# A change to a kernel

A Trainium2 kernel in Tile. Each change is traced through the code before it is run; then its result is given, and at the end why.

## The inputs

From the reference program:

~~~python
D_MODEL = 1024
BATCH = 1
SEQ = 512
DEPTH = 2
GRID_W = 64
CTX_LEN = 256
D_FF = 4 * D_MODEL
D_MIX = D_MODEL
CHUNK = 64
Q_BLOCK = 128
EPS = 1e-6
ROPE_THETA = 10000.0
GLA_H = 8
GLA_DK = D_MIX // (4 * GLA_H)
GLA_DV = D_MIX // (2 * GLA_H)
GLA_LR = 16
GLA_TAU = 16.0
ATT_H = 8
ATT_KV = 2
ATT_HD = D_MIX // (2 * ATT_H)
ML_H = 8
ML_HD = D_MIX // (2 * ML_H)
ML_D = ML_H * ML_HD
CONV_W = 3
RET_H = 8
RET_HD = D_MIX // (2 * RET_H)
RET_D = RET_H * RET_HD
AB_SIZES = (GLA_H * GLA_DK, GLA_H * GLA_DK, GLA_H * GLA_DV, GLA_H * GLA_DV, GLA_LR, GLA_LR, ATT_H * ATT_HD, ATT_KV * ATT_HD, ATT_KV * ATT_HD)
AB_IN = sum(AB_SIZES)
CD_SIZES = (ML_D, ML_D, RET_D, RET_D, RET_D, RET_D)
CD_IN = sum(CD_SIZES)
N_EVEN = (DEPTH + 1) // 2
N_ODD = DEPTH // 2
kernel_name = 'hybrid_gla_gqa_mlstm_retention_dit'
_drawn_inputs = setup_inputs
def setup_inputs(seed: int = 0) -> dict:
    key = jax.random.key(seed)
    ks = iter(jax.random.split(key, 32))
    def nrm(shape, s):
        return jax.random.normal(next(ks), shape, jnp.float32) * s
    f_bias = jnp.linspace(3.0, 6.0, ML_H, dtype=jnp.float32)
    ret_logit = jnp.log(2.0 ** (5.0 + jnp.arange(RET_H, dtype=jnp.float32)) - 1.0)
    return {
        'x': nrm((BATCH, SEQ, D_MODEL), 1.0),
        'c': nrm((BATCH, D_MODEL), 1.0),
        'ctx': nrm((BATCH, CTX_LEN, D_MODEL), 1.0),
        'c_ctx': nrm((D_MODEL,), 1.0),
        'ada_w': nrm((DEPTH, D_MODEL, 6 * D_MODEL), D_MODEL ** -0.5),
        'ada_b': nrm((DEPTH, 6 * D_MODEL), 0.02),
        'norm_g': 1.0 + nrm((DEPTH, 4, D_MODEL), 0.05),
        'w_out': nrm((DEPTH, D_MIX, D_MODEL), D_MIX ** -0.5),
        'mlp_w1': nrm((DEPTH, D_MODEL, D_FF), D_MODEL ** -0.5),
        'mlp_w2': nrm((DEPTH, D_FF, D_MODEL), D_FF ** -0.5),
        'ab_w_in': nrm((N_EVEN, D_MODEL, AB_IN), D_MODEL ** -0.5),
        'gla_w_gate': nrm((N_EVEN, 2, GLA_LR, GLA_H * GLA_DK), GLA_LR ** -0.5),
        'gla_b_gate': nrm((N_EVEN, 2, GLA_H * GLA_DK), 0.02),
        'gla_norm_g': 1.0 + nrm((N_EVEN, GLA_DV), 0.05),
        'att_qk_norm_g': 1.0 + nrm((N_EVEN, 2, ATT_HD), 0.05),
        'cd_w_in': nrm((N_ODD, D_MODEL, CD_IN), D_MODEL ** -0.5),
        'ml_conv_w': nrm((N_ODD, CONV_W, ML_D), CONV_W ** -0.5),
        'ml_conv_b': nrm((N_ODD, ML_D), 0.02),
        'ml_w_qkv': nrm((N_ODD, 3, ML_H, ML_HD, ML_HD), ML_HD ** -0.5),
        'ml_w_gate': nrm((N_ODD, 2, 3 * ML_D, 2 * ML_H), (3 * ML_D) ** -0.5),
        'ml_b_gate': jnp.concatenate([nrm((N_ODD, 2, ML_H), 0.1), f_bias + nrm((N_ODD, 2, ML_H), 0.1)], axis=-1),
        'ml_norm_g': 1.0 + nrm((N_ODD, ML_HD), 0.05),
        'ml_skip': 1.0 + nrm((N_ODD, ML_D), 0.05),
        'ret_decay_logit': ret_logit + nrm((N_ODD, 2, RET_H), 0.1),
        'ret_norm_g': 1.0 + nrm((N_ODD, RET_HD), 0.05),
    }
def setup_inputs(seed=0):
    import zlib
    import numpy as np
    out = dict(_drawn_inputs(seed))
    spreads = {}
    factors = {'gla_b_gate': 7.603,
     'att_qk_norm_g': 8.0,
     'ml_conv_b': 3.916,
     'ml_norm_g': 30.167,
     'ml_skip': 31.104,
     'ret_norm_g': 23.725,
     'gla_norm_g': 3.093}
    for name, (base, spread) in spreads.items():
        noise = np.random.default_rng([zlib.crc32(name.encode()), seed]).standard_normal(out[name].shape)
        drawn = base * np.exp(spread * noise) if base else spread * noise
        out[name] = jnp.asarray(drawn.astype(out[name].dtype))
    for name, factor in factors.items():
        out[name] = (out[name] * factor).astype(out[name].dtype)
    return out
~~~

## The kernel

This version passes the check below. Parts that the changes do not touch are left out, as marked.

~~~python
from contextlib import ExitStack, contextmanager
import numpy as np
import concourse.bass as bass
import concourse.tile as tile
from concourse import mybir
F32 = mybir.dt.float32
F32R = mybir.dt.float32r
I32 = mybir.dt.int32
AF = mybir.ActivationFunctionType
ALU = mybir.AluOpType
AX = mybir.AxisListType
PSUM = bass.MemoryType.PSUM
DRAM = bass.MemoryType.DRAM
D = 1024
NT = 6
TOK = 768
# ... lines 17 to 19 left out
def _consts():
    f = np.float32
    p = np.arange(128)
    same = (p[:, None] // 64) == (p[None, :] // 64)
    cols = {}
# ... lines 25 to 30 left out
        cols[k] = cols[k] / 16.0
    indf = np.zeros((128, 6, 11))
    indb = np.zeros((128, 6, 11))
    for c in range(12):
        t, cc = divmod(c, 2)
        sf, sb = gla_slot(c)
        if sf is not None:
            indf[64 * cc:64 * cc + 64, t, sf] = 1 / 16.0
        if sb is not None:
            indb[64 * cc:64 * cc + 64, t, sb] = 1 / 16.0
    cols["indf"] = indf.reshape(128, 66)
    cols["indb"] = indb.reshape(128, 66)
    j = p[:, None] % 64
    i = np.arange(64)[None, :]
# ... lines 45 to 55 stand in the diff
    cols["wgm"] = np.concatenate([(q == 0) | (q == 2) | (p[:, None] == 96), (q == 1) | (p[:, None] == 97)], 1) * 1.0
    n = np.arange(512)
    inv = 10000.0 ** (-np.arange(0, 32, 2, dtype=f) / f(32))
    ar = (n // 64)[:, None].astype(f) * inv.astype(f)
    ac = (n % 64)[:, None].astype(f) * inv.astype(f)
    cos = np.concatenate([np.cos(ar), np.cos(ar), np.cos(ac), np.cos(ac)], 1)
    sin = np.concatenate([-np.sin(ar), np.sin(ar), -np.sin(ac), np.sin(ac)], 1)
    cols["cos"] = cos.reshape(4, 128, 64).transpose(1, 0, 2).reshape(128, 256)
    cols["sin"] = sin.reshape(4, 128, 64).transpose(1, 0, 2).reshape(128, 256)
    k = np.arange(128)
    cols["df"] = np.maximum(k[None, :] - p[:, None], 0)
# ... lines 67 to 81 left out
def gla_slot(c):
    sf = c if c <= 10 else None
    if c < 4:
        sb = 7 + c
    else:
        sb = c - 5 if c >= 5 else None
    return sf, sb
def tile_slot(t):
    sf = t if t <= 4 else None
    if t < 2:
        sb = 3 + t
    else:
# ... lines 94 to 100 stand in the diff
_L1R_CONST = ["df", "db", "md", "rexp"]
_CORDER = _P_CONST + _L0_CONST + _ROPE + ["rsel"] + _L1M_CONST + _L1S_CONST + _L1R_CONST
def const_array():
    c = _consts()
    return np.ascontiguousarray(np.concatenate([c[k] for k in _CORDER], 1))
# ... lines 106 to 111 left out
    return off, o
PLAN = {
    "start": "tttttt",
    "gla": "GGGqGlGaaGlGqaaGGaGllaaaGqaaaGaGlGlaGqGaaa",
    "att": "QQSSSSQSSSfSVSfSSSVSfSSSVfQSSSVSSVSSSVfQfVSSVSfVSVQSSVSVSVfVSVSSVSVSSVSVSVMSVSMVSVSVSSVSVSVMVVVVVVVM",
# ... lines 117 to 122 stand in the diff
        self.tc, self.nc, self.a, self.out = tc, tc.nc, a, out
        self.n = 0
        self.coff, self.cn = const_offsets()
    def T(self, pool, shape, dt=F32, tag=None, bufs=None):
        self.n += 1
        kw = {}
        if bufs:
            kw["bufs"] = bufs
        nm = f"x{self.n}"
        return pool.tile(shape, dt, name=nm, tag=tag or nm, **kw)
    @contextmanager
    def pool(self, name, side=None, space=None, bufs=1):
# ... lines 135 to 147 left out
    def pa(self):
        return self.T(self.ps, [128, 1024], F32, tag="A", bufs=2)
    def pb(self):
        return self.T(self.ps, [128, 512], F32, tag="B", bufs=2)
    def pm(self):
        return self.T(self.ps, [128, 512], F32, tag="M", bufs=1)
    def po(self):
        return self.T(self.ps, [128, 512], F32, tag="O", bufs=1)
# ... lines 156 to 158 left out
    def big(self, pool, dt=F32, n=TOK):
        return self.T(pool, [128, 4 * n], dt, tag="big", bufs=4).rearrange("p (k n) -> p k n", k=4)
    def split(self, hi, lo, src):
        self.nc.scalar.copy(hi, src)
        self.nc.vector.tensor_tensor(out=lo, in0=src, in1=hi.bitcast(F32), op=ALU.subtract)
    def rstd(self, ss, w, n):
        nc = self.nc
        st = lambda: self.T(self.cst, [128, 16], F32, tag="st", bufs=16)[:, :w]
# ... lines 167 to 188 left out
    def ada_setup(self):
        nc = self.nc
        cc = self.T(self.cst, [16, 128])
# ... lines 192 to 199 left out
        ps = self.pb()
        nc.tensor.transpose(ps[:, :16], t, self.C["ident"][:16, :16])
        nc.vector.tensor_copy(self.sT[:, :, 0:2], ps[:, :16].rearrange("p (j k) -> p k j", j=2))
        self.mod = {}
    def ada_steps(self, layer, parts, ps):
        nc = self.nc
        W = self.a["ada_w"][layer]
        c0, nw = parts[0] * 1024, len(parts)
        n = 256 * nw
        for k in range(8):
            rs = []
            for h in range(nw):
                raw = self.T(self.w1, [128, 1024], F32, tag="raw", bufs=3)
# ... lines 213 to 220 left out
    def ada_finish(self, layer, parts, ps, n, rows):
        nc = self.nc
        raw = self.T(self.w1, [128, 1024], F32, tag="raw", bufs=3)
        bt, gm = raw[:, :n], raw[:, n:2 * n]
        nc.gpsimd.memset(bt, 0.0)
        nc.gpsimd.memset(gm, 1.0)
        cut = lambda ap: ap.rearrange("(g n) -> g n", n=n)
        off = 0.0
        for i, part in enumerate(parts):
            gain = {1: 0, 2: 1, 4: 2, 5: 3}.get(part)
            for r in rows[i]:
                nc.sync.dma_start(out=bt[r, :], in_=cut(self.a["ada_b"][layer, part * 1024:(part + 1) * 1024]))
                if gain is not None:
                    nc.sync.dma_start(out=gm[r, :], in_=cut(self.a["norm_g"][layer, gain]))
            off = 1.0 if part in (1, 4) else 0.0
        assert len(parts) == 1 or not any(p in (1, 4) for p in parts)
        nc.vector.tensor_tensor(out=bt, in0=bt, in1=ps, op=ALU.add)
# ... lines 238 to 253 stand in the diff
                                  in_=W[kk * 256:(kk + 1) * 256, c0 + x * 512:c0 + (x + 1) * 512].rearrange("(k p) n -> p k n", p=128))
# ... lines 255 to 270 stand in the diff
        j = 0 if stream == "lat" else 1
        self.nc.sync.dma_start(out=t, in_=md[j:j + 1, o:o + 1024].to_broadcast([128, 1024]))
        return t
    def startup(self, uT):
        nc = self.nc
        W = self.a["ada_w"][0]
        with self.pool("p0") as pp:
            rows = self.T(pp, [24, 128])
            nc.sync.dma_start(out=rows[0:16, :], in_=self.a["ada_b"][0, 0:2048].rearrange("(r p) -> r p", p=128))
            nc.sync.dma_start(out=rows[16:24, :], in_=self.a["norm_g"][0, 0].rearrange("(r p) -> r p", p=128))
            pt = self.pb()
# ... lines 282 to 285 left out
            w, md = {}, {}
            def tokens(t):
                xt = self.T(pp, [128, 1024], F32, tag="xt", bufs=5)
                nc.sync.dma_start(out=xt, in_=self.x_in(t))
                ss = self.T(self.cst, [128, 1], F32, tag="ss", bufs=8)
# ... lines 291 to 299 left out
            def shifts(d):
                raw = self.T(pp, [128, 8, 2, 128], F32, tag="ad", bufs=3)
# ... lines 302 to 311 left out
                pc = self.pb()
# ... lines 313 to 318 left out
            def modulate(d):
# ... lines 320 to 323 left out
                hi, lo = uT[0][d // 4][:, d % 4], uT[1][d // 4][:, d % 4]
# ... lines 325 to 336 left out
            acc = [a0[:, :512], a0[:, 512:], a1[:, :512], a1[:, 512:], self.pm(), self.po()]
# ... lines 338 to 343 left out
    def prep(self, xt, gs, sh, un, uT, col):
        nc = self.nc
        ss = self.T(self.cst, [128, 1], F32, tag="ss", bufs=8)
# ... lines 347 to 356 left out
    def post(self, y, xt, gg, jk):
        nc = self.nc
        ss = self.T(self.cst, [128, 1], F32, tag="ss", bufs=8)
# ... lines 360 to 363 left out
    def post_halves(self, ss, xt, yg, out=None):
# ... lines 365 to 373 left out
    def w_split(self, pool, n, dmas, tags=("wh", "wl"), into=None):
        raw = self.T(self.w1, [128, 1024], F32, tag="raw", bufs=3)
        dmas(raw)
        hi, lo = into or [self.T(pool, [128, 1024], F32R, tag=t) for t in tags]
        self.split(hi[:, :n], lo[:, :n], raw[:, :n])
        return hi, lo
    def w_unit(self, W, segs, kk, into=None):
        n = sum(w for _, w in segs)
        def dm(raw):
            o = 0
            for c0, w in segs:
                dst = raw[:, :2 * n].rearrange("p (k n) -> p k n", k=2)[:, :, o:o + w]
                self.nc.sync.dma_start(out=dst, in_=W[kk * 256:(kk + 1) * 256, c0:c0 + w].rearrange("(k p) n -> p k n", p=128))
                o += w
        hi, lo = self.w_split(self.w1, 2 * n, dm, into=into)
# ... lines 389 to 399 stand in the diff
    def proj_steps(self, W, segs, uT, tiles, evac, both=False, w=None):
        n = sum(w for _, w in segs)
        w = w or self.w_cols(W, segs)
        for t in tiles:
            ps = (self.pmo if both else self.pm)()
            for k in range(8):
                st = [uT[i][k // 4][:, k % 4, t * 128:(t + 1) * 128] for i in range(2)]
                self.mm3(ps[:, :n], st, w[k], k == 0, k == 7)
            evac(t, ps)
            yield
    def proj_ch(self, *args, **kw):
        for _ in self.proj_ch_steps(*args, **kw):
            pass
    def proj_ch_steps(self, W, c0, uT, lo_tok, evac, both=True):
        w = self.w_cols(W, [(c0, 512)])
        spans = [(0, 512), (512, 768)] if lo_tok == 0 else [(256, 768)]
        for fs in ((0, 1), (2, 3)):
            ps = {}
            for s0, s1 in spans:
                for f in fs:
                    if f not in ps:
                        ps[f] = self.pa() if lo_tok == 0 else self.pmo() if both else self.pm()
                    for k in range(8):
                        st = [w[k][i][:, f * 128:(f + 1) * 128] for i in range(2)]
                        mv = [uT[i][k // 4][:, k % 4, s0:s1] for i in range(2)]
# ... lines 425 to 432 left out
    def w_out_unit(self, layer, k, xw=None, into=None):
# ... lines 434 to 443 left out
    def out_proj(self, layer, ws, yT, src, dst, uT, rest, xw, tiles, tc0, shared=0):
        nc = self.nc
        W = self.a["w_out"][layer]
# ... lines 447 to 450 left out
        def proj(t):
            ps = self.pa()
            c = t * 128 - tc0
            for n in range(2):
                for k in range(8):
                    st = [yT(i, k)[:, c:c + 128] for i in range(2)]
                    mv = [ws[k][i][:, n * 512:(n + 1) * 512] for i in range(2)]
# ... lines 458 to 460 left out
        for t in tiles:
            stream = "ctx" if t < 2 else "lat"
            if stream != cur:
# ... lines 464 to 466 left out
                sh = self.bcast(rest, layer, 3, stream, *tag("sh", 1))
# ... lines 468 to 472 left out
            self.post(pss.pop(t), xt, gg, un)
            nc.sync.dma_start(out=dst(t), in_=xt)
            self.prep(xt, gs, sh, un, uT, t * 128 - tc0)
    def mlp(self, layer, uT, n, hp, hpool, yacc, xw, spans, done, side=iter(())):
# ... lines 477 to 483 stand in the diff
            return self.w_split(self.w1, 1024, lambda raw: nc.sync.dma_start(out=raw, in_=W2[f * 128:(f + 1) * 128, :]))
        def matmuls(w1, ps, s0, s1):
            for k in range(8):
                st = [w1[i][:, k * 128:(k + 1) * 128] for i in range(2)]
                mv = [uT[i][k // 4][:, k % 4, s0:s1] for i in range(2)]
                for p, c0, c1 in ps:
                    if c0 <= s0 and s1 <= c1:
                        self.mm3(p[:, s0 - c0:s1 - c0], st, mv, k == 0, k == 7)
        def wide():
            return [(self.pa(), 0, n)]
# ... lines 494 to 500 stand in the diff
                    nc.scalar.activation(out=hT[0][:, f, c0:c1], in_=h[:, c0:c1], func=AF.Square)
            if f < 3:
                nc.scalar.activation(out=hT[0][:, f], in_=h, func=AF.Square)
            for p, c0, c1 in ps:
                nc.vector.tensor_tensor(out=h[:, c0:c1], in0=h[:, c0:c1], in1=p[:, :c1 - c0], op=ALU.mult)
                if f == 3:
# ... lines 507 to 539 stand in the diff
                        st = [hT[i][:, f, t * 128:(t + 1) * 128] for i in range(2)]
                        mv = [w2[f][i][:, m * 512:(m + 1) * 512] for i in range(2)]
                        self.mm3(ps, st, mv, f == 0, f == 3)
# ... lines 543 to 558 stand in the diff
        ss = self.T(self.cst, [128, 16], F32, tag="st", bufs=16)[:, :w]
        nc.vector.tensor_reduce(out=ss, in_=scr, axis=AX.X, op=ALU.add)
        r = self.rstd(ss, w, nd)
        nc.vector.tensor_tensor(out=out, in0=o, in1=r.unsqueeze(2).to_broadcast([128, w, nd]), op=ALU.mult)
        return r
    def gla(self, ga, gqk, gv, lr, done):
        nc, C = self.nc, self.C0
        mm = nc.tensor.matmul
# ... lines 567 to 580 stand in the diff
        nc.vector.tensor_scalar(out=lo, in0=lo, scalar1=C["wgm"][:, 1:2], scalar2=None, op0=ALU.mult)
        nc.vector.scalar_tensor_tensor(out=wgr, in0=wgr.bitcast(F32), scalar=C["wgm"][:, 0:1], in1=lo, op0=ALU.mult, op1=ALU.add)
        st = self.T(ga, [128, 6, 128], F32, tag="E", bufs=1)
        nc.gpsimd.memset(st[:, :, 96:128], 0.0)
        nc.gpsimd.memset(st[:, :, 96:98], 1.0)
        for g in range(2):
            nc.scalar.copy(st[:, :, 32 * g:32 * g + 32].bitcast(F32R), lr)
        nc.vector.tensor_tensor(out=st[:, :, 64:96], in0=lr, in1=st[:, :, 0:32], op=ALU.subtract)
        pt = self.pa()
        for t in range(6):
# ... lines 591 to 600 stand in the diff
                mm(pz[:, t * 128:(t + 1) * 128], lrT[:, t * 128:(t + 1) * 128], wgr[:, p * 128:(p + 1) * 128], start=True, stop=True)
            t1 = self.T(ga, [128, 768], F32, tag="t1", bufs=2)
            lg = self.T(ga, [128, 768], F32, tag="lg", bufs=1)
            nc.scalar.activation(out=t1, in_=pz[:, :768], func=AF.Abs)
# ... lines 605 to 619 stand in the diff
            pc = cum("trif", "trib")
# ... lines 621 to 644 stand in the diff
            nc.vector.tensor_tensor(out=dec, in0=dec, in1=C["greset"], op=ALU.mult)
            D0 = self.T(ga, [128, 768], F32, tag="t1", bufs=2)
            nc.scalar.copy(D0[:, :704].rearrange("p (e s) -> p e s", s=11), dec.unsqueeze(1).to_broadcast([128, 64, 11]))
            pu = self.pa()
# ... lines 649 to 687 stand in the diff
            for h in range(2):
                nc.vector.copy_predicated(As[:, h * 384:(h + 1) * 384].rearrange("p (t i) -> p t i", i=64),
                                          C["upper"].bitcast(I32).unsqueeze(1).to_broadcast([128, 6, 64]),
                                          pA[1][:, h].rearrange("p (t i) -> p t i", i=64))
            Av = As.rearrange("p (x i) -> p x i", i=64)
            nc.vector.tensor_tensor(out=Av, in0=Av, in1=C["diag2"].unsqueeze(1).to_broadcast([128, 12, 64]), op=ALU.mult)
            po = self.pa()
            for kind in range(2):
                for x in range(12):
                    t, h = divmod(x, 2)
                    for cc in range(2):
                        c = 2 * t + cc
                        R = slice(64 * cc, 64 * cc + 64)
                        o = po[R, x * 64:(x + 1) * 64]
# ... lines 702 to 709 stand in the diff
            self.norm_heads(ov, 12, t1.rearrange("p (x i) -> p x i", i=64), gqk[p].rearrange("p (x i) -> p x i", i=64))
            done(p)
            yield
    def rope(self, eng, x, w, cos, sin, t1, nt):
        xs = lambda ap: ap.rearrange("p t h (a b c) -> p t h a b c", a=2, b=2)
        x6, t6 = xs(x), xs(t1)
        s5 = sin.rearrange("p t (a b c) -> p t a b c", a=2, b=2)
        for t in range(nt):
# ... lines 718 to 789 left out
    def attention(self, at, qs_d, kst, av, yA, fill, gating):
        nc = self.nc
        mm = nc.tensor.matmul
# ... lines 793 to 801 left out
        st = lambda: self.T(self.cst, [128, 16], F32, tag="st", bufs=16)[:, :8]
        P, rs, qs, held = [[] for _ in range(6)], [st() for _ in range(6)], [], []
# ... lines 804 to 881 left out
    def layer0(self):
        nc, a = self.nc, self.a
        uT = self.new_uT(self.r1, TOK)
        acc = self.startup(uT)
        qs_d = self.T(self.dram, [TOK, 1024])
        on_d, sg_d = self.T(self.dram, [512, TOK]), self.T(self.dram, [TOK, 512])
        W = a["ab_w_in"][0]
# ... lines 889 to 964 left out
        ws = [self.w_out_unit(0, k) for k in range(5)]
# ... lines 966 to 985 left out
                def done(t, m, y, ss):
                    stream = "ctx" if t < 2 else "lat"
                    if not mods:
                        self.next_u = self.new_uT(self.r2, TOK)
                        mods["ctx"] = [self.bcast(xw, l, part, "ctx", "xh", 3) for l, part in ((0, 5), (1, 1), (1, 0))]
                        big = self.T(self.r1, [128, 3072], F32, tag="big", bufs=4)
                        mods["lat"] = [self.bcast(None, l, part, "lat", None, tile=big[:, i * 1024:(i + 1) * 1024])
                                       for i, (l, part) in enumerate(((0, 5), (1, 1), (1, 0)))]
                    gg, gs, sh = mods[stream]
                    if m == 0:
                        cur[0:2] = [self.T(xw, [128, 1024], F32, tag=tag, bufs=3) for tag in ("xl", "xl" if t < 2 else "xh")]
                    xt, u = cur[0:2]
                    nc.vector.tensor_tensor(out=u[:, m * 512:(m + 1) * 512], in0=y, in1=gg[:, m * 512:(m + 1) * 512], op=ALU.mult)
                    if m == 0:
                        nc.sync.dma_start(out=xt, in_=self.xs1[t * 128:(t + 1) * 128, :])
                        return
                    for k in {0: (0,), 1: (1,), 3: (2,), 4: (3,)}.get(t, ()):
                        rv_weights(k)
                    self.post_halves(ss, xt, u, self.xs2[t * 128:(t + 1) * 128, :])
                    self.prep(xt, gs, sh, u, self.next_u, t * 128)
# ... lines 1006 to 1017 left out
    def spill_tok(self, c0, uT, tiles, dst, rope, both=True, w=None, pool=None):
# ... lines 1019 to 1028 left out
    def spill_ch(self, c0, uT, dst, both=True):
# ... lines 1030 to 1037 left out
        mm = nc.tensor.matmul
# ... lines 1039 to 1044 left out
        wh, wl = self.T(m1, [128, 12, 128], F32R), self.T(m1, [128, 12, 128], F32R)
        self.split(wh, wl, wraw)
        wg = self.T(m1, [128, 12, 32])
# ... lines 1048 to 1083 left out
        mm = nc.tensor.matmul
        C = self.load_consts(m2, _L1S_CONST, rows=64)
        g4 = self.T(m2, [128, 768])
        nc.scalar.copy(g4, pg[:, :768])
        ps = self.pa()
# ... lines 1089 to 1105 left out
        F, B = slice(0, 8), slice(32, 40)
# ... lines 1107 to 1149 left out
        pt = self.pa()
# ... lines 1151 to 1159 left out
        return self.T(pool, [128, 512], F32, tag="t2", bufs=10)
    def t3(self, pool):
        return self.T(pool, [128, 780], F32, tag="t3", bufs=4)
    def mlstm_pair(self, m3, p, qkv, cols, so, r_d, s_d, Xs, om_d):
        nc = self.nc
        mm = nc.tensor.matmul
        qT, kT, vT = (x[:, p] for x in qkv)
        tr = lambda dst, src: nc.tensor.transpose(dst, src, self.C["ident"])
# ... lines 1168 to 1199 left out
        P = [[None, None], [None, None]]
# ... lines 1201 to 1259 left out
        C = self.load_consts(m3, _L1R_CONST, self.t2(m3))
        lg, tmp = lt[:, 0], lt[:, 1]
# ... lines 1262 to 1285 left out
            nc.gpsimd.tensor_tensor(out=Ds[:, h4], in0=Ds[:, h4], in1=over(C["md"]), op=ALU.mult)
# ... lines 1287 to 1297 left out
        tr = lambda dst, x: nc.tensor.transpose(dst, x, self.C["ident"])
        q, k, v, qd, qdT, qkT = ld
# ... lines 1300 to 1321 left out
        mm = nc.tensor.matmul
        lam, Ds = tabs[2:4]
        qdT, qkT, kd, v = front
# ... lines 1325 to 1352 left out
        mm = self.nc.tensor.matmul
        qdT, qkT, kd, v = front
        po = self.po()
# ... lines 1356 to 1436 left out
                        tiles = [self.T(self.r2, [128, 3072], F32R, tag="big", bufs=4) for _ in range(2)]
# ... lines 1438 to 1441 left out
                        tiles = [self.T(self.r1, [128, 3072], F32R, tag="big", bufs=4) for _ in range(2)]
# ... lines 1443 to 1453 left out
        uT3.append([self.big(self.r1, F32R, 512) for _ in range(2)])
# ... lines 1455 to 1463 left out
            def done(i, m, y, ss):
                t = i + 2
                if not mods:
                    mods.append(self.bcast(xw, 1, 5, "lat", "xh", 3))
                if m == 0:
                    last[:] = [self.T(xw, [128, 1024], F32, tag="xl", bufs=3) for _ in range(2)]
                    nc.sync.dma_start(out=last[0], in_=self.xs1[t * 128:(t + 1) * 128, :])
                xt, yg = last
                (nc.gpsimd if i == 3 and m == 0 else nc.vector).tensor_tensor(out=yg[:, m * 512:(m + 1) * 512], in0=y, in1=mods[0][:, m * 512:(m + 1) * 512], op=ALU.mult)
                if m:
                    self.post_halves(ss, xt, yg, self.out[0, i * 128:(i + 1) * 128, :])
# ... lines 1475 to 1510 left out
~~~

## The check

Each version is built for the chip and then run in the instruction-level simulator with its race detector on. The run must end, and the outputs must be finite and agree with the reference within bounds. A version can fail by a data race, a semaphore race, a deadlock, NaN or inf, wrong values, a read of memory that it has not written, or a refusal by the build. The simulator fills memory that was never written with NaN and refuses most reads of bytes that still belong to an earlier tile. Tile gives a tile its slot at its first write; tiles of one tag take their slots in the order in which the code first writes them, while other ready work may be reordered; a deadlock over slots is found when the kernel is built. The race detector takes semaphore waits and drains, with what follows from them, as order. Queue order serves between TensorE's matmuls and transposes, except in the row-tile case below; on another engine it does not order a compute instruction's write after an earlier compute instruction's read, whatever the distance. It also counts as data races, when nothing orders them, two engines on one PSUM bank and 32-partition quadrant, reads included; two matmuls from different row tiles of one tiling mode into one bank and quadrant; and two Pool instructions in which different Q7 cores both read or both write the same 16 partitions, the cores being counted from each operand's start partition. A wait on an engine's compute instruction covers its earlier compute instructions. Most reads of SBUF or PSUM bytes last written under another tensor's name are refused, padding included.

## Change 1, to the kernel above

~~~diff
--- before.py
+++ after.py
@@ -45,11 +45,11 @@
     cols["diag2"] = 1.0 + (j == i)
     cols["upper"] = 1.0 * (j > i)
     reset = np.ones((128, 11))
-    for h in range(2):
-        reset[64 * h:64 * h + 32, 0] = 0
-        reset[64 * h + 32:64 * h + 64, 10] = 0
+    reset[:64, 0] = 0
+    reset[64:, 10] = 0
     cols["greset"] = reset
     q = p[:, None] // 32
+    cols["ghead"] = 1.0 * (q % 2 == np.arange(2)[None, :])
     cols["asel"] = 1.0 * (p[:, None] % 32 == np.arange(2)[None, :])
     h8 = np.arange(512)
     cols["rsel"] = 1.0 * (p[:, None] == (h8 % 128 // 64) * 4 + h8 // 128)
@@ -94,7 +94,7 @@
         sb = t - 3 if t >= 3 else None
     return sf, sb
 _P_CONST = ["ident", "asel"]
-_L0_CONST = ["trif", "trib", "sxf", "sxb", "indf", "indb", "diag2", "upper", "greset", "wgm"]
+_L0_CONST = ["trif", "trib", "sxf", "sxb", "indf", "indb", "diag2", "upper", "greset", "ghead", "wgm"]
 _ROPE = ["cos", "sin"]
 _L1M_CONST = ["gsel"]
 _L1S_CONST = ["mreset"]
@@ -117,6 +117,8 @@
     "pre": 7,
     "l1": "tPPPtPDtPPPPzPPPPLPzPPPLzzFFgULFwgULBFgwgwwwYwwMUBMMMBURBRRwR",
     "side": [1, 2, 3, 4],
+    "mlp": ["PshPsPshPsPshPshsPss", "PhPPhPPhPhP"],
+    "ahead": (2, 2),
 }
 class Kern:
     def __init__(self, tc, a, out):
@@ -238,16 +240,19 @@
         nc.vector.scalar_tensor_tensor(out=bt, in0=bt, scalar=off, in1=gm, op0=ALU.add, op1=ALU.mult)
         for i, part in enumerate(parts):
             md = self.T(self.dram, [2, 1024])
-            for j in range(2):
-                nc.sync.dma_start(out=cut(md[j]), in_=bt[rows[i][j], :])
+            for j, r in enumerate(rows[i]):
+                nc.sync.dma_start(out=cut(md[j]), in_=bt[r, :])
             self.mod[layer, part] = (md, 0)
     def ada_part(self, layer, part, pool):
         nc = self.nc
         W = self.a["ada_w"][layer]
         c0 = part * 1024
-        ps = self.pb()
+        ns = 1 if layer == 1 and part > 1 else 2
+        md = self.T(self.dram, [2, 1024])
+        held = []
         for x in range(2):
-            acc = [self.T(pool, [128, 512], F32, tag="sp", bufs=2) for _ in range(2)]
+            acc = [self.T(pool, [128, 512], F32, tag="sp", bufs=2) for _ in range(ns)]
+            held += [(j, x, acc[j]) for j in range(ns)]
             for kk in range(4):
                 raw = self.T(self.w1, [128, 1024], F32, tag="raw", bufs=3)
                 nc.sync.dma_start(out=raw.rearrange("p (k n) -> p k n", k=2),
@@ -255,16 +260,35 @@
                 yield
                 for k in range(2):
                     w = raw[:, k * 512:(k + 1) * 512]
-                    for j in range(2):
+                    for j in range(ns):
                         c = self.sT[:, 2 * kk + k, j:j + 1]
                         if kk == 0 and k == 0:
                             nc.vector.tensor_scalar(out=acc[j], in0=w, scalar1=c, scalar2=None, op0=ALU.mult)
                         else:
                             nc.vector.scalar_tensor_tensor(out=acc[j], in0=w, scalar=c, in1=acc[j], op0=ALU.mult, op1=ALU.add)
-            for j in range(2):
-                q = 32 * (2 * x + j)
-                nc.tensor.matmul(ps[q:q + 32, :], self.ones, acc[j], start=True, stop=True)
-        self.ada_finish(layer, [part], ps, 512, [[slice(32 * j, 128, 64) for j in range(2)]])
+            if len(held) == 2:
+                ps = self.pb()
+                for i, (_, _, r) in enumerate(held):
+                    nc.tensor.matmul(ps[32 * i:32 * i + 32, :], self.ones, r, start=True, stop=True)
+                self.ada_rows(layer, part, ps, [(y * 512, j) for j, y, _ in held], md)
+                held = []
+        self.mod[layer, part] = (md, 0)
+    def ada_rows(self, layer, part, ps, rows, md):
+        nc = self.nc
+        raw = self.T(self.w1, [128, 1024], F32, tag="raw", bufs=3)
+        bt, gm = raw[:64, :512], raw[:64, 512:]
+        nc.gpsimd.memset(bt, 0.0)
+        nc.gpsimd.memset(gm, 1.0)
+        gain = {1: 0, 2: 1, 4: 2, 5: 3}.get(part)
+        for i, (c, _) in enumerate(rows):
+            r = slice(32 * i, 32 * i + 1)
+            nc.sync.dma_start(out=bt[r], in_=self.a["ada_b"][layer:layer + 1, part * 1024 + c:part * 1024 + c + 512])
+            if gain is not None:
+                nc.sync.dma_start(out=gm[r], in_=self.a["norm_g"][layer, gain:gain + 1, c:c + 512])
+        nc.vector.tensor_tensor(out=bt, in0=bt, in1=ps[:64], op=ALU.add)
+        nc.vector.scalar_tensor_tensor(out=bt, in0=bt, scalar=1.0 if part in (1, 4) else 0.0, in1=gm, op0=ALU.add, op1=ALU.mult)
+        for i, (c, j) in enumerate(rows):
+            nc.sync.dma_start(out=md[j:j + 1, c:c + 512], in_=bt[32 * i:32 * i + 1])
     def bcast(self, pool, layer, part, stream, tag, bufs=1, tile=None):
         md, o = self.mod[layer, part]
         t = self.T(pool, [128, 1024], F32, tag=tag, bufs=bufs) if tile is None else tile
@@ -389,11 +413,11 @@
         return [(hi[:, j * n:(j + 1) * n], lo[:, j * n:(j + 1) * n]) for j in range(2)]
     def w_cols(self, W, segs):
         return [x for kk in range(4) for x in self.w_unit(W, segs, kk)]
-    def mm3(self, out, st, mv, start, stop):
+    def mm3(self, out, st, mv, start, stop, partial=False):
         mm = self.nc.tensor.matmul
-        mm(out, st[0], mv[0], start=start, stop=False)
-        mm(out, st[0], mv[1], start=False, stop=False)
-        mm(out, st[1], mv[0], start=False, stop=stop)
+        mm(out, st[0], mv[0], start=start, stop=False, skip_group_check=partial)
+        mm(out, st[0], mv[1], start=False, stop=False, skip_group_check=partial)
+        mm(out, st[1], mv[0], start=False, stop=stop, skip_group_check=partial)
     def proj_tok(self, *args, **kw):
         for _ in self.proj_steps(*args, **kw):
             pass
@@ -477,7 +501,8 @@
         nc = self.nc
         W1, W2 = self.a["mlp_w1"][layer], self.a["mlp_w2"][layer]
         nt = n // 128
-        def load1(f, pool=xw, tags=("xh", "xl")):
+        half = n // 2
+        def load1(f, pool=self.w1, tags=("wh", "wl")):
             return self.w_split(pool, 1024, lambda raw: nc.sync.dma_start(
                 out=raw.rearrange("p (k n) -> p k n", k=8), in_=W1[:, f * 128:(f + 1) * 128].rearrange("(k p) n -> p k n", p=128)), tags)
         def load2(f):
@@ -494,7 +519,8 @@
         def evac(f, ps, hT):
             h = self.T(hpool, [128, n], F32, tag="h", bufs=1)
             if f == 3:
-                ps = [(p[:, a - c0:b - c0], a, b) for p, c0, c1 in ps for a, b in ((0, 256), (256, n))]
+                ps = [(p[:, max(a, c0) - c0:min(e, c1) - c0], max(a, c0), min(e, c1)) for a, e in ((0, 256), (256, n))
+                      for p, c0, c1 in ps if max(a, c0) < min(e, c1)]
             for p, c0, c1 in ps:
                 nc.scalar.activation(out=h[:, c0:c1], in_=p[:, :c1 - c0], func=AF.Relu)
                 if f == 3:
@@ -507,33 +533,127 @@
                     nc.vector.tensor_tensor(out=hT[1][:, f, c0:c1], in0=h[:, c0:c1], in1=hT[0][:, f, c0:c1].bitcast(F32), op=ALU.subtract)
             if f < 3:
                 nc.vector.tensor_tensor(out=hT[1][:, f], in0=h, in1=hT[0][:, f].bitcast(F32), op=ALU.subtract)
-        def hidden(b):
-            hT = [self.big(r, F32R, n) for r in hp]
-            w2, f = [], 0
+        def weights2(b):
+            def block(x, y, tag):
+                r = self.T(xw, [128, 1024], F32, tag=tag, bufs=3).rearrange("p (f n) -> p f n", f=2)
+                nc.sync.dma_start(out=r, in_=W2[b * 512 + x * 256:b * 512 + x * 256 + 256, y * 512:(y + 1) * 512].rearrange("(f p) n -> p f n", p=128))
+                return r
+            sub = lambda out, x, y: nc.gpsimd.tensor_tensor(out=out, in0=x, in1=y, op=ALU.subtract)
+            def pair(x):
+                hi, lo = [self.T(self.w1, [128, 1024], F32R, tag=t).rearrange("p (f n) -> p f n", f=2) for t in ("wh", "wl")]
+                self.split(hi, lo, x)
+                return hi, lo
+            b11, b21, b12, b22 = block(0, 0, "xh"), block(1, 0, "xh"), block(0, 1, "xh"), block(1, 1, "xl")
+            t3 = self.T(xw, [128, 1024], F32, tag="xl", bufs=3).rearrange("p (f n) -> p f n", f=2)
+            sub(t3, b22, b12)
+            sub(b12, b12, b11)
+            yield pair(b11)
+            sub(b11, b22, b12)
+            yield pair(b21)
+            sub(b21, b21, b11)
+            for x in (b11, b12, t3, b21, b22):
+                yield pair(x)
+        def values2(hh, ring):
+            a11, a12, a21, a22 = (hh[:, f:f + 2, c:c + half] for c in (0, half) for f in (0, 2))
+            k = [0]
+            def pair(x, between=()):
+                c = k[0] % 4
+                k[0] += 1
+                hi, lo = [r[:, c].rearrange("p (f n) -> p f n", f=2) for r in ring]
+                if between:
+                    v = self.T(hpool, [128, n], F32, tag="h", bufs=1).rearrange("p (f n) -> p f n", f=2)
+                    op(v, *x)
+                    x = v
+                    nc.scalar.copy(hi, x)
+                    for out, i0, i1, o in between:
+                        op(out, i0 or x, i1 or x, o)
+                    op(lo, x, hi.bitcast(F32), ALU.subtract)
+                else:
+                    self.split(hi, lo, x)
+                return hi, lo
+            op = lambda out, x, y, o: nc.vector.tensor_tensor(out=out, in0=x, in1=y, op=o)
+            yield pair(a11)
+            yield pair(a12)
+            op(a21, a11, a21, ALU.subtract)
+            yield pair((a22, a21, ALU.subtract), ((a11, None, a11, ALU.add), (a12, a12, None, ALU.subtract)))
+            for x in (a11, a21, a22, a12):
+                yield pair(x)
+        def evac2(f, ps, hh):
+            ps = [(p[:, max(a, c0) - c0:min(e, c1) - c0], max(a, c0), min(e, c1)) for a, e in ((0, half), (half, n))
+                  for p, c0, c1 in ps if max(a, c0) < min(e, c1)] if f == 3 else [(p[:, :c1 - c0], c0, c1) for p, c0, c1 in ps]
+            h = self.T(hpool, [128, n], F32, tag="h", bufs=1)
+            for p, c0, c1 in ps:
+                nc.scalar.activation(out=h[:, c0:c1], in_=p, func=AF.Relu)
+                nc.vector.tensor_tensor(out=hh[:, f, c0:c1], in0=h[:, c0:c1], in1=p, op=ALU.mult)
+        half_banks = lambda: [(self.pb(), 0, 512)] + ([(self.pb(), 512, n)] if n > 512 else [])
+        def hidden2(b):
+            hh = self.big(hp[0], F32, n)
+            ring = [self.big(hp[1], F32R, n) for _ in range(2)]
+            wp, vp = weights2(b), values2(hh, ring)
+            ws, vs, f = [], [], 0
+            group[b] = ws, vs, wp, vp
             if b == 0:
                 f = 3 if n > 512 else 4
-                w1 = [load1(x) for x in range(3)] + [load1(x, self.w1, ("wh", "wl")) for x in range(3, f)]
+                w1 = [load1(x) for x in range(f)]
                 o, m = [(self.po(), 0, 512)], (self.pm(), 512 if n > 512 else 0, n)
                 ps = [o + [m], wide(), wide()] if n > 512 else [o, wide(), wide(), [m]]
                 for s in spans[0]:
                     for x in range(f):
                         matmuls(w1[x], ps[x], *s)
                 for x in range(f):
-                    w2.append(load2(x))
-                    evac(x, ps[x], hT)
+                    evac2(x, ps[x], hh)
+                vs.append(next(vp))
+                yield
             for f in range(f, 4):
                 w1 = load1(b * 4 + f)
-                w2.append(load2(b * 4 + f))
-                ps = wide()
+                ps = half_banks()
                 for s in spans[1]:
                     matmuls(w1, ps, *s)
-                next(side, None)
+                evac2(f, ps, hh)
+                yield
+        def second2(b):
+            ht = nt // 2
+            ws, vs, wp, vp = group.pop(b)
+            banks = []
+            for i, (c, start) in enumerate(((0, 1), (1, 1), (0, 0), (1, 1), (0, 0), (0, 0), (1, 0))):
+                while len(ws) < min(i + PLAN["ahead"][0], 7):
+                    ws.append(next(wp))
+                while len(vs) < min(i + PLAN["ahead"][1], 7):
+                    vs.append(next(vp))
+                if i < 2:
+                    p = self.pa()
+                    banks.append([p[:, :512], p[:, 512:]] + ([(self.pm, self.po)[i]()] if ht > 2 else []))
+                acc, w, v = banks[c], ws[i], vs[i]
+                for j in range(ht):
+                    for f in range(2):
+                        self.mm3(acc[j], [v[x][:, f, j * 128:(j + 1) * 128] for x in range(2)], [w[x][:, f] for x in range(2)], bool(start) and f == 0, f == 1, True)
+                th, ch, new = ((0, 0, 1), (0, 0, 0), (0, 1, 1), (1, 1, 1), (1, 1, 0), (1, 0, 1), (0, 1, 0))[i]
+                for j in range(ht):
+                    dst = yacc2(th * ht + j)[:, ch * 512:(ch + 1) * 512]
+                    if b == 0 and new:
+                        nc.scalar.copy(dst, acc[j])
+                    else:
+                        nc.vector.tensor_tensor(out=dst, in0=dst, in1=acc[j], op=ALU.add)
+                yield
+        group = {}
+        ys = []
+        def yacc2(t):
+            while len(ys) <= t:
+                ys.append(yacc(len(ys)))
+            return ys[t]
+        def hidden(b, hT):
+            hT += [self.big(r, F32R, n) for r in hp]
+            for f in range(4):
+                w1 = load1(b * 4 + f)
+                ps = half_banks()
+                for s in spans[1]:
+                    matmuls(w1, ps, *s)
                 evac(f, ps, hT)
-            return hT, w2
+                yield
         def second(b, hT, w2):
             for t in range(nt):
                 y = yacc(t)
-                ss = self.T(self.cst, [128, 2], F32, tag="ss2", bufs=4) if b == 7 else None
+                ss = self.T(self.cst, [128, 2], F32, tag="ss2", bufs=4)
                 for m in range(2):
                     ps = self.pmo()
                     for f in range(4):
@@ -543,16 +663,21 @@
                     if m == 0 and t in PLAN["side"]:
                         next(side, None)
                     dst = y[:, m * 512:(m + 1) * 512]
-                    if b == 0:
-                        nc.scalar.copy(dst, ps)
-                    else:
-                        nc.vector.tensor_tensor(out=dst, in0=dst, in1=ps, op=ALU.add)
-                    if b == 7:
-                        jk = self.T(hpool, [128, n], F32, tag="h", bufs=1)[:, :512]
-                        nc.scalar.activation(out=jk, in_=dst, func=AF.Square, accum_out=ss[:, m:m + 1])
-                        done(t, m, dst, ss)
-        for b in range(8):
-            second(b, *hidden(b))
+                    nc.vector.tensor_tensor(out=dst, in0=dst, in1=ps, op=ALU.add)
+                    jk = self.T(hpool, [128, n], F32, tag="h", bufs=1)[:, :512]
+                    nc.scalar.activation(out=jk, in_=dst, func=AF.Square, accum_out=ss[:, m:m + 1])
+                    done(t, m, dst, ss)
+        hT = []
+        for _ in hidden2(0):
+            next(side, None)
+        for b in range(7):
+            steps = {"h": hidden2(b + 1) if b < 6 else hidden(7, hT), "P": second2(b), "s": side}
+            for c in PLAN["mlp"][0 if n > 512 else 1] if b < 6 else "PsPsPsPsPsPPhshshshs":
+                if c == "v":
+                    group[b + 1][1].append(next(group[b + 1][3]))
+                else:
+                    next(steps[c], None)
+        second(7, hT, [load2(28 + f) for f in range(4)])
     def norm_heads(self, o, w, scr, out, nd=64):
         nc = self.nc
         nc.scalar.activation(out=scr, in_=o, func=AF.Square)
@@ -567,14 +692,14 @@
         wg = self.T(ga, [128, 512], F32, tag="As", bufs=1)
         wgr = self.T(ga, [128, 512], F32R)
         nc.gpsimd.memset(wg, 0.0)
-        wv = wg.rearrange("p (x d c) -> p x d c", d=2, c=32)
+        wv = wg.rearrange("p (x d n) -> p x d n", d=2, n=64)
         for d in range(2):
             for g in range(3):
                 nc.sync.dma_start(out=wv[32 * g + 16 * d:32 * g + 16 * d + 16, :, d, :],
-                                  in_=self.a["gla_w_gate"][0, d].rearrange("r (x c) -> r x c", c=32))
+                                  in_=self.a["gla_w_gate"][0, d].rearrange("r (x n) -> r x n", n=64))
             for r in (96, 97):
                 nc.sync.dma_start(out=wv[r:r + 1, :, d, :],
-                                  in_=self.a["gla_b_gate"][0, d:d + 1].rearrange("r (x c) -> r x c", c=32))
+                                  in_=self.a["gla_b_gate"][0, d:d + 1].rearrange("r (x n) -> r x n", n=64))
         lo = self.T(ga, [128, 512], F32, tag="t1", bufs=2)
         nc.scalar.copy(wgr, wg)
         nc.vector.tensor_tensor(out=lo, in0=wg, in1=wgr.bitcast(F32), op=ALU.subtract)
@@ -591,10 +716,10 @@
             nc.tensor.transpose(pt[:, t * 128:(t + 1) * 128], st[:, t], self.C["ident"])
         lrT = self.T(ga, [128, 768], F32R)
         nc.scalar.copy(lrT, pt[:, :768])
-        Xs = [(self.T(ga, [128, 768]), self.T(ga, [128, 256])) for _ in range(2)]
-        for X, XC in Xs:
-            nc.gpsimd.memset(X, 0.0)
-            nc.gpsimd.memset(XC, 0.0)
+        X, XC = self.T(ga, [128, 708]), self.T(ga, [128, 256])
+        nc.gpsimd.memset(X, 0.0)
+        nc.gpsimd.memset(XC, 0.0)
+        xc = XC.rearrange("p (e c) -> p e c", c=4)
         for p in range(4):
             pz = self.pa()
             for t in range(6):
@@ -605,15 +730,15 @@
             nc.scalar.activation(out=t1, in_=t1, func=AF.Exp, scale=-1.0)
             nc.scalar.activation(out=t1, in_=t1, func=AF.Ln, bias=1.0)
             nc.vector.scalar_tensor_tensor(out=lg, in0=pz[:, :768], scalar=0.0, in1=t1, op0=ALU.min, op1=ALU.subtract)
-            lgv = lg.rearrange("p (x d c) -> p x d c", d=2, c=32)
+            lgv = lg.rearrange("p (t d n) -> p t d n", d=2, n=64)
             def cum(cf, cb):
                 pc = self.pa()
                 for d, cm in enumerate((cf, cb)):
                     mm(pc[:, d * 512:d * 512 + 384], C[cm], lgv[:, :, d, :], start=True, stop=True)
-                return pc.rearrange("p (d n) -> p d n", d=2)[:, :, :384].rearrange("p d (x c) -> p d x c", c=32)
+                return pc.rearrange("p (d n) -> p d n", d=2)[:, :, :384].rearrange("p d (t n) -> p d t n", n=64)
             def expo(ps4, sign, tag):
                 e = self.T(ga, [128, 768], F32, tag=tag, bufs=1)
-                ev = e.rearrange("p (x d c) -> p d x c", d=2, c=32)
+                ev = e.rearrange("p (t d n) -> p d t n", d=2, n=64)
                 for d in range(2):
                     nc.scalar.activation(out=ev[:, d], in_=ps4[:, d], func=AF.Exp, scale=sign)
                 return e
@@ -621,24 +746,26 @@
             E = expo(pc, 1.0, "E")
             Ei = expo(pc, -1.0, "Ei")
             Ek = expo(cum("sxf", "sxb"), 1.0, "Ek")
-            gqkv = gqk[p].rearrange("p (q t h c) -> p q (t h) c", q=2, h=2, c=32)
+            gqkv = gqk[p].rearrange("p (q t n) -> p q t n", q=2, n=64)
             for e, s in ((E, 0), (Ei, 1), (Ek, 1)):
-                ev = e.rearrange("p (x d c) -> p x d c", d=2, c=32)
-                nc.vector.tensor_tensor(out=ev, in0=ev, in1=gqkv[:, s].unsqueeze(2).to_broadcast([128, 12, 2, 32]), op=ALU.mult)
+                ev = e.rearrange("p (t d n) -> p t d n", d=2, n=64)
+                nc.vector.tensor_tensor(out=ev, in0=ev, in1=gqkv[:, s].unsqueeze(2).to_broadcast([128, 6, 2, 64]), op=ALU.mult)
             tr = []
-            for e, tag in ((E, "qdT"), (Ei, "kiT")):
+            for e in (E, Ei):
                 pt = self.pa()
                 for t in range(6):
                     nc.tensor.transpose(pt[:, t * 128:(t + 1) * 128], e[:, t * 128:(t + 1) * 128], self.C["ident"])
-                o = self.T(ga, [128, 768], F32, tag=tag, bufs=1)
-                nc.scalar.copy(o, pt[:, :768])
-                tr.append(o)
-            qdT, kiT = tr
+                tr.append(pt)
+            qdT = [self.T(ga, [128, 768], F32, tag=f"qdT{h}", bufs=1) for h in range(2)]
+            for h in range(2):
+                nc.scalar.activation(out=qdT[h], in_=tr[0][:, :768], func=AF.Copy, scale=C["ghead"][:, h:h + 1])
+            kiT = self.T(ga, [128, 768], F32, tag="kiT", bufs=1)
+            nc.scalar.copy(kiT, tr[1][:, :768])
             yield
             pd = self.pb()
             for t in range(6):
                 for g in range(4):
-                    ind = C["indf" if g % 2 == 0 else "indb"][:, t * 11:(t + 1) * 11]
+                    ind = C["indf" if g < 2 else "indb"][:, t * 11:(t + 1) * 11]
                     mm(pd[32 * g:32 * g + 32, :11], lg[:, t * 128 + 32 * g:t * 128 + 32 * g + 32], ind, start=t == 0, stop=t == 5)
             dec = self.T(self.cst, [128, 16], F32, tag="st", bufs=16)[:, :11]
             nc.scalar.activation(out=dec, in_=pd[:, :11], func=AF.Exp)
@@ -649,39 +776,36 @@
             for c in range(12):
                 t, cc = divmod(c, 2)
                 for g in range(4):
-                    s = gla_slot(c)[g % 2]
+                    s = gla_slot(c)[g // 2]
                     if s is None:
                         continue
                     s0 = (s % 2) * 512 + (s // 2) * 64
                     mm(pu[32 * g:32 * g + 32, s0:s0 + 64], Ek[64 * cc:64 * cc + 64, t * 128 + 32 * g:t * 128 + 32 * g + 32],
-                       gv[p][64 * cc:64 * cc + 64, t * 128 + (g // 2) * 64:t * 128 + (g // 2) * 64 + 64], start=True, stop=True)
+                       gv[p][64 * cc:64 * cc + 64, t * 128 + (g % 2) * 64:t * 128 + (g % 2) * 64 + 64], start=True, stop=True)
             U = self.T(ga, [128, 768], F32, tag="Ei", bufs=1)
             for b in range(2):
                 n = 6 - b
                 nc.scalar.copy(U[:, :704].rearrange("p (e s) -> p s e", s=11)[:, b::2],
                                pu[:, b * 512:b * 512 + n * 64].rearrange("p (s e) -> p s e", s=n))
-            for h in range(2):
-                X, XC = Xs[h]
-                for d in range(2):
-                    r = slice(64 * h + 32 * d, 64 * h + 32 * d + 32)
-                    xc = XC[r].rearrange("p (e c) -> p e c", c=4)
-                    if d == 0:
-                        nc.vector.tensor_tensor_scan(out=X[r, 0:704], data0=D0[r, :704], data1=U[r, :704], initial=0.0, op0=ALU.mult, op1=ALU.add)
-                        nc.gpsimd.tensor_copy(xc[:, :, 1:4], X[r, 0:704].rearrange("p (e s) -> p e s", s=11)[:, :, 0:3])
-                    else:
-                        nc.vector.tensor_tensor_scan(out=X[r, 3:707][:, ::-1], data0=D0[r, :704][:, ::-1], data1=U[r, :704][:, ::-1],
-                                                     initial=0.0, op0=ALU.mult, op1=ALU.add)
-                        nc.gpsimd.tensor_copy(xc[:, :, 0:3], X[r, 3:707].rearrange("p (e s) -> p e s", s=11)[:, :, 8:11])
+            for d in range(2):
+                r = slice(64 * d, 64 * d + 64)
+                if d == 0:
+                    nc.vector.tensor_tensor_scan(out=X[r, 0:704], data0=D0[r, :704], data1=U[r, :704], initial=0.0, op0=ALU.mult, op1=ALU.add)
+                    nc.gpsimd.tensor_copy(xc[r, :, 1:4], X[r, 0:704].rearrange("p (e s) -> p e s", s=11)[:, :, 0:3])
+                else:
+                    nc.vector.tensor_tensor_scan(out=X[r, 3:707][:, ::-1], data0=D0[r, :704][:, ::-1], data1=U[r, :704][:, ::-1],
+                                                 initial=0.0, op0=ALU.mult, op1=ALU.add)
+                    nc.gpsimd.tensor_copy(xc[r, :, 0:3], X[r, 3:707].rearrange("p (e s) -> p e s", s=11)[:, :, 8:11])
             yield
             pA = []
             for d in range(2):
                 pa = self.pa()
                 for t in range(6):
                     for h in range(2):
-                        g = slice(32 * (2 * h + d), 32 * (2 * h + d) + 32)
+                        g = slice(32 * (2 * d + h), 32 * (2 * d + h) + 32)
                         for cc in range(2):
                             s = slice(t * 128 + cc * 64, t * 128 + cc * 64 + 64)
-                            mm(pa[64 * cc:64 * cc + 64, h * 512 + t * 64:h * 512 + t * 64 + 64], kiT[g, s], qdT[g, s], start=True, stop=True)
+                            mm(pa[64 * cc:64 * cc + 64, h * 512 + t * 64:h * 512 + t * 64 + 64], kiT[g, s], qdT[h][g, s], start=True, stop=True)
                 pA.append(pa.rearrange("p (h n) -> p h n", h=2)[:, :, :384])
             As = self.T(ga, [128, 768], F32, tag="As", bufs=1)
             nc.scalar.copy(As.rearrange("p (h n) -> p h n", h=2), pA[0])
@@ -702,8 +826,8 @@
                         if kind == 0:
                             mm(o, As[R, (h * 6 + t) * 64:(h * 6 + t) * 64 + 64], gv[p][R, t * 128 + h * 64:t * 128 + h * 64 + 64], start=x in (0, 8), stop=False)
                         else:
-                            st = Xs[h][0][:, c - 1:c + 693:11] if c >= 4 else Xs[h][1].rearrange("p (e c) -> p e c", c=4)[:, :, c]
-                            mm(o, qdT[:, t * 128 + cc * 64:t * 128 + cc * 64 + 64], st, start=False, stop=x in (7, 11))
+                            st = X[:, c - 1:c + 693:11] if c >= 4 else xc[:, :, c]
+                            mm(o, qdT[h][:, t * 128 + cc * 64:t * 128 + cc * 64 + 64], st, start=False, stop=x in (7, 11))
             yield
             t1 = self.T(ga, [128, 768], F32, tag="t1", bufs=2)
             ov = po[:, :768].rearrange("p (x i) -> p x i", i=64)
~~~

### Trace

1. Hunks in order.
- Constants: `greset` is regrouped by direction, and `ghead` [128,2] is added.
- `PLAN` gains `mlp` and `ahead`.
- `ada_part`/`ada_rows`: `ns`, tags `sp`, `raw`, `B`, DRAM `md`.
- `mm3` gains `skip_group_check`.
- `mlp`: `load1` moves to `wh`/`wl`. A seven-product scheme covers b=0..6 (tags `xh`, `xl`, `big`, `h`; PSUM `A`, `M`, `O`), and the hidden stage uses `B`.
- `gla`: the order changes from (h,d) to (d,h), with one `X` [128,708], one `XC` and two masked `qdT`.

2. Does `ada_rows` read unwritten PSUM? With ns=2, `held` fills once per x, giving rows (x·512,0) and (x·512,1). With ns=1 it fills after x=1, giving (0,0) and (512,0), and two `sp` tiles are live against `bufs=2`. The matmuls write `ps[0:32]` and `ps[32:64]`, and the add reads exactly `ps[:64]`. With ns=1, `md` row 1 is never written. `bcast` reads it only for "ctx". The printed ctx requests are (0,5), (1,1) and (1,0), all ns=2, and the printed layer-1 request is "lat". The layer-1 `out_proj` call is left out.

3. Weight algebra, in generator order.
- t3=B22−B12, then b12:=B12−B11=T1, and B11 is yielded.
- b11:=B22−T1=T2, and B21 is yielded.
- b21:=B21−T2=−T4.
- T2, T1, T3, −T4 and B22 are then yielded.

Each in-place `sub` is traced after the `pair` that reads the old value, so Tile sees a write after a read. All operands are SBUF fp32 over 128 partitions, which is legal for GpSimd.

4. Value algebra. The outer loop is `c` and the inner is `f`, so a11 and a12 are the first token half. A11 and A12 are yielded, then a21:=A11−A21=S3 and v=A22−S3=S2. The `between` ops give a11:=S2+A11=S1 and a12:=A12−S2=S4. The yield order is A11, A12, S2, S1, S3, A22, S4. `op` is bound before the first `pair` runs.

5. The seven steps by hand.
- i=0: bank set 0 = A11B11, into C11 (new).
- i=1: set 1 = A12B21, added to C11.
- i=2: set 0 += S2T2 = U2, into C12 (new).
- i=3: set 1 restarts at S1T1, into C22 (new).
- i=4: set 0 += S3T3 = U3, added to C22.
- i=5: set 0 −= A22T4, into C21 (new).
- i=6: set 1 += S4B22, added to C12.

This is the Winograd form. At b=0 each quadrant of `yacc` gets its copy before any add, so no unwritten byte is read.

6. Does accumulation survive the reads in between? Each `acc[j]` is a whole 512-column bank, so a `start` clears only its own bits. The Trainium skill, "PSUM — Partial Sum Buffer", states three things: the last-matmul flag has no effect, engine reads of a partial sum are allowed when synchronised, and only TensorE changes the written-bits. Steps 2, 4, 5 and 6 therefore add. The group check is switched off by the final `True` argument.

7. PSUM count for n=768. Here ht=3, set 0 is A+M and set 1 is A+O, so six banks are held through `second2`. `half_banks` takes both `B` slots inside one `h` step and frees them in `evac2`. `ada_part` now takes `B` and releases it inside one `s` step, where the old version held it across yields. The total is 8 banks with no holder crossing a step. For n=512, ht=2 and only `A` is held. The contents of `side` are left out.

8. Ring slots. With ahead 2, step i issues value i+1. Value 4 lands in slot 0 at step 3, last read at step 0, and value 6 lands in slot 2 at step 5. Each slot holds n = 2·half elements, matching the [2, half] view. At b=0, the early `next(vp)` reads f=0:2, already written by `evac2`.

9. Slot cycles in SBUF.
- `xh` holds 3 of 3. The last one is released by `pair(b21)` at step 4, before the next group's blocks.
- `xl` holds 2 of 3.
- `wh`/`wl` have about three live, or four at b=0 and for `load2`. The printed `w_cols` already holds four.
- `big` peaks at hh(b), hh(b+1) and two ring tiles. If both `hp` entries are one pool, that is 4 of `bufs=4`.
- ring(b+1) is first written after all seven P steps of b.
- At b=6 the string `PsPsPsPsPsPPhshshshs` puts `hidden(7)` after the last P, so the two `hT` tiles find freed slots.
- The arguments `hp` and `yacc` are left out, so other tenants of those pools cannot be counted.

10. Step counts. Each of the three strings has seven P and four h. For n=768, `side` advances 2+6·9+9=65 times before the first `done`, against 1+28+28=57 before, so `self.mod` is filled no later. `evac` at f=3 yields (0,256), (256,512) and (512,768), each inside one bank.

11. GLA layout. Partitions are now 64d+32h. Several places agree with this: `indf if g < 2`, `gla_slot(c)[g // 2]`, the head `g % 2` into `gv`, and `reset[:64,0]` / `reset[64:,10]`.
- In `pu`, forward quadrants 0 and 1 get bank c%2=cc. Backward quadrants 2 and 3 get 7+c or c−5, which is bank 1−cc. Each bank and quadrant thus has one row tile.
- Slots 0..10 are all written in both directions.
- In `pA`, row tile 2d+h goes to bank h of a separate `pa` per d, so no collision arises.

12. Merged state. For c=4 the slice is columns 3..696, and for c=11 it is 10..703, 64 elements below 708. Backward column c−1 is slot c−4: at c=11 that is slot 7, the finished ctx state. `qdT[h]` is zero on the other head's rows through `ghead`, so the K=128 product picks one head. Both `pt` tiles fit the two `A` slots. The Trainium skill, "ScalarE: Activation LUTs", allows scale as a per-partition operand. `C["ghead"]` is in `_L0_CONST`.

13. Pool copies. The d=0 copy touches partitions 0..63 and the d=1 copy touches 64..127, so they are disjoint, and each repeats with the same cores over p. The `XC` memset and the d=1 copy write the same tile from different cores, which is a dependency that Tile tracks. The unwritten `xc` columns keep the memset zeros. Space in `ga` falls: 2048 columns become 964+768.

14. Weighing. No fault follows from the printed lines. The riskiest new access is the non-start accumulation into banks read mid-group, closed by whole-bank `acc[j]` and `skip_group_check=partial`. The residual risks, in order, are a slot cycle on `big` or `M`/`O` from unseen tenants, then a builder refusal at `i0 or x` or the scaled Copy. The version is expected to pass.

Verdict before the run: it passes the check (chance of passing: 66 in 100).

### Result

The version passed the check.

## Why change 1 passed

A near version deadlocked:

~~~text
DeadlockException: Deadlock detected!
Tile x1258_8126 (needed by I-8127, InstTensorTensor from kernel.py::574) is waiting for a slot of tag 'h' of pool 'h0' (bufs=1); all of that tag's slots are held by x1255_8113.
Tile x1249_8056 (needed by I-8119, InstTensorTensor from kernel.py::535) is waiting for a slot of tag 'big' of pool 'r1' (bufs=4); all of that tag's slots are held by x1182_7530, x1183_7531, x1184_7532, x1248_8055.
Tile x1279_8362 (needed by I-8364, InstTensorCopy from kernel.py::164) is waiting for a slot of tag 'wh' of pool 'w1' (bufs=5); all of that tag's slots are held by x1256_8121, x1261_8155, x1269_8245, x1271_8272, x1274_8301.
[cut]
~~~

From that version to this one:

~~~diff
--- before.py
+++ after.py
@@ -611,6 +611,4 @@
                     matmuls(w1, ps, *s)
                 evac2(f, ps, hh)
-                if f == 1:
-                    vs.append(next(vp))
                 yield
         def second2(b):
@@ -675,6 +673,9 @@
         for b in range(7):
             steps = {"h": hidden2(b + 1) if b < 6 else hidden(7, hT), "P": second2(b), "s": side}
-            for c in PLAN["mlp"][0 if n > 512 else 1]:
-                next(steps[c], None)
+            for c in PLAN["mlp"][0 if n > 512 else 1] if b < 6 else "PsPsPsPsPsPPhshshshs":
+                if c == "v":
+                    group[b + 1][1].append(next(group[b + 1][3]))
+                else:
+                    next(steps[c], None)
         second(7, hT, [load2(28 + f) for f in range(4)])
     def norm_heads(self, o, w, scr, out, nd=64):
~~~

The tightest place is tag `big` (`bufs=4`) at b=6. `second2(6)` needs `hh` and two `ring` tiles, which is three slots. `hidden(7, hT)` needs two more, five in all. The code keeps them apart with `if b < 6 else "PsPsPsPsPsPPhshshshs"`, where all seven P come before the first h.

The near version used `PLAN["mlp"]` at b=6 as well, where an h follows the first P. The message fits that order. x1182, x1183 and x1184 are likely `hh` and `ring` of group 6, and x1248 is likely `hT[0]`. x1249 is likely `hT[1]`, whose first write is `tensor_tensor(out=hT[1][:, f], in0=h, ...)`, and it finds no slot.

That write reads `h`, so the single slot of tag `h` stays held (x1255). The second P step needs `v` of the same tag in `op(v, *x)` (likely x1258). `second2(6)` therefore cannot finish and never frees `big`. The full `wh` tag likely follows from that stall.

For b below 6 the same interleaving is safe, because `evac2` writes only `hh`, the fourth slot, and then releases `h`. The repair also drops an early `next(vp)` at `f == 1`, which first wrote the next group's `ring`; the printed messages name no such write. The rule is Tile's slot allocation applied to the code's counts, and the message confirms it. No chip run is shown.

The trace in hindsight. Step 9 decided it: `big` at 4 of 4, and the b=6 string placing `hidden(7)` after the last P. It did not name the link through tag `h`.

Step 7 is false in "no holder crossing a step": the `A`, `M` and `O` tiles of `second2` cross P steps, while `B` is freed within a step. Step 3 is false in "Each in-place `sub` is traced after the `pair` that reads the old value" for `sub(b12, b12, b11)`: no `pair` reads the old B12, which only the `sub` into `t3` and that `sub` itself read. The counts 65, 57, 696, 703 and 964 recount correctly.

Steps 2, 7 and 9 rested on left-out lines (the layer-1 `out_proj` call, `side`, `hp`, `yacc`). The message makes it likely that both `hp` entries are `r1` in that call, and it shows `wh` with `bufs=5`. The pass settles the slot-cycle doubt and the builder doubts on `i0 or x` and the scaled Copy.

To carry over. When generator stages are interleaved by a plan string, count the live tiles per tag for every trip, including the last one where a different stage takes more tiles. Check whether the waiting write holds a `bufs=1` tile that the releasing stage needs.
